# A change to a kernel

A Trainium2 kernel in Tile for eight cores. Each change is traced through the code before it is run; then its result is given, and at the end why.

## The inputs

From the reference program:

~~~python
D_MODEL = 1024
BATCH = 1
SEQ = 1024
DEPTH = 1
D_RNN = D_MODEL
RG_HEADS = 4
RG_BLOCK = D_RNN // RG_HEADS
RG_C = 8.0
CONV4_WIDTH = 4
D_CONV = D_MODEL
CONV3_WIDTH = 3
D_FF = ((8 * D_MODEL + 3 * 256 - 1) // (3 * 256)) * 256
PLE_DIM = 256
EPS = 1e-6
IN_SPLITS = (D_RNN, D_RNN, D_CONV, D_CONV, D_CONV, D_MODEL, D_MODEL)
W_IN = sum(IN_SPLITS)
IN_OFFSETS = tuple(int(v) for v in np.cumsum(IN_SPLITS)[:-1])
kernel_name = "hybrid_rglru_shortconv_block"
_drawn_inputs = setup_float32
def setup_float32(seed: int = 0) -> dict:
    key = jax.random.key(0)
    ks = jax.random.split(key, 20)
    def nrm(k, shape, fan_in):
        return jax.random.normal(k, shape, jnp.float32) * (fan_in ** -0.5)
    def gain(k, shape):
        return 1.0 + 0.05 * jax.random.normal(k, shape, jnp.float32)
    def bias(k, shape):
        return 0.02 * jax.random.normal(k, shape, jnp.float32)
    x = jax.random.normal(ks[0], (BATCH, SEQ, D_MODEL), jnp.float32)
    p = jax.random.normal(ks[1], (DEPTH, BATCH, SEQ, PLE_DIM), jnp.float32)
    g_mix = gain(ks[2], (DEPTH, D_MODEL))
    w_in = nrm(ks[3], (DEPTH, D_MODEL, W_IN), D_MODEL)
    conv4_w = nrm(ks[4], (DEPTH, CONV4_WIDTH, D_RNN), CONV4_WIDTH)
    conv4_b = bias(ks[5], (DEPTH, D_RNN))
    w_rg_r = nrm(ks[6], (DEPTH, RG_HEADS, RG_BLOCK, RG_BLOCK), RG_BLOCK)
    b_rg_r = bias(ks[7], (DEPTH, RG_HEADS, RG_BLOCK))
    w_rg_i = nrm(ks[8], (DEPTH, RG_HEADS, RG_BLOCK, RG_BLOCK), RG_BLOCK)
    b_rg_i = bias(ks[9], (DEPTH, RG_HEADS, RG_BLOCK))
    a_c = jax.random.uniform(ks[10], (DEPTH, D_RNN), jnp.float32, minval=0.9, maxval=0.999)
    a0 = a_c ** (1.0 / RG_C)
    lru_lambda = jnp.log(a0) - jnp.log1p(-a0)
    conv3_w = nrm(ks[11], (DEPTH, CONV3_WIDTH, D_CONV), CONV3_WIDTH)
    w_out = nrm(ks[12], (DEPTH, D_MODEL, D_MODEL), D_MODEL)
    g_ffn = gain(ks[13], (DEPTH, D_MODEL))
    w_gate_up = nrm(ks[14], (DEPTH, D_MODEL, 2 * D_FF), D_MODEL)
    w_down = nrm(ks[15], (DEPTH, D_FF, D_MODEL), D_FF)
    g_ple = gain(ks[16], (DEPTH, D_MODEL))
    w_ple_gate = nrm(ks[17], (DEPTH, D_MODEL, D_MODEL), D_MODEL)
    w_ple = nrm(ks[18], (DEPTH, PLE_DIM, D_MODEL), PLE_DIM)
    g_final = gain(ks[19], (D_MODEL,))
    return {"x": x, "p": p, "g_mix": g_mix, "w_in": w_in, "conv4_w": conv4_w,
            "conv4_b": conv4_b, "w_rg_r": w_rg_r, "b_rg_r": b_rg_r, "w_rg_i": w_rg_i,
            "b_rg_i": b_rg_i, "lru_lambda": lru_lambda, "conv3_w": conv3_w, "w_out": w_out,
            "g_ffn": g_ffn, "w_gate_up": w_gate_up, "w_down": w_down, "g_ple": g_ple,
            "w_ple_gate": w_ple_gate, "w_ple": w_ple, "g_final": g_final}
def setup_float32(seed=0):
    import zlib
    import numpy as np
    out = dict(_drawn_inputs(seed))
    spreads = {}
    factors = {'b_rg_r': 62.554, 'b_rg_i': 38.711, 'g_ple': 7.587}
    for name, (base, spread) in spreads.items():
        noise = np.random.default_rng([zlib.crc32(name.encode()), seed]).standard_normal(out[name].shape)
        drawn = base * np.exp(spread * noise) if base else spread * noise
        out[name] = __import__('jax').numpy.asarray(drawn.astype(out[name].dtype))
    for name, factor in factors.items():
        out[name] = (out[name] * factor).astype(out[name].dtype)
    return out
def setup_inputs():
    return {k: jnp.asarray(v).astype(jnp.bfloat16) for k, v in setup_float32(0).items()}
~~~

## The kernel

This version passes the check below. Lines that stand in the diff are not repeated here, as marked.

~~~python
# ... lines 1 to 3 stand in the diff
F32 = mybir.dt.float32
ALU = mybir.AluOpType
ACT = mybir.ActivationFunctionType
ET = mybir.EngineType
EPS = 1e-6
GROUPS = [list(range(8))]
HALF = 512
TOK = 64
FFH = 1408
CHUNKS = ((0, 512), (512, 512), (1024, 384))
def input_shard_spec():
    own = ("core_a", "core_b", "hbm")
    return {
        "w_rg_r": (None, None, None, "hbm"),
        "w_rg_i": (None, None, None, "hbm"),
        "b_rg_r": (None, ("core_a", "core_b"), "hbm"),
        "b_rg_i": (None, ("core_a", "core_b"), "hbm"),
        "lru_lambda": (None, own),
        "conv3_w": (None, None, own),
    }
def kernel(tc, ins, outs):
    nc = tc.nc
# ... lines 26 to 59 stand in the diff
        p1 = ppool.enter_context(tc.sbuf_pool(name="p1", bufs=1))
        queue = []
        def ld(out, in_, depth=4):
            q = sp.dma_start(out=out, in_=in_)
            if len(queue) >= depth:
                tc.add_manual_dep(
                    q.ins, queue[-depth].ins.name,
                    mybir.DependencyInfo(mybir.DependencyClass.Sync, mybir.DependencyReason.DATA),
                    reason="bound the loads in flight")
            queue.append(q)
        x_ap = ins["x"][0]
        xraw = {}
# ... lines 72 to 90 stand in the diff
            win[name] = p1.tile([128, 8, 128], BF, name="win_" + name)
            ld(win[name][:], w_in[:, :, bass.ds(idx * 128 + blk * 1024, 128)])
# ... lines 93 to 107 stand in the diff
        xs = []
        for s in range(2):
            t = cpool.tile([128, 512], BF, name=f"xs{s}")
            for c in range(2):
                ld(t[c * 64:(c + 1) * 64, :],
                   x_ap[bass.ds(pid * TOK + s * HALF, TOK), c * 512:(c + 1) * 512])
            xs.append(t)
# ... lines 115 to 196 stand in the diff
            for kk in range(2):
                k = kp * 2 + kk
                for i in range(4):
                    pe.transpose(tp[:, kk, i * 128:(i + 1) * 128], xn[i][:, k * 128:(k + 1) * 128], ident[:])
            for kk in range(2):
                k = kp * 2 + kk
                if kk == 0:
                    act.activation(xT[h][:, k, :], tp[:, kk, :], ACT.Copy, scale=gmix(k))
                else:
                    dve.tensor_scalar(xT[h][:, k, :], tp[:, kk, :], gmix(k), None, op0=ALU.mult)
        def block(h, name):
            ps = mm_tile("ps" + name)
            for k in range(8):
                pe.matmul(ps[:], win[name][:, k, :], xT[h][:, k, :], start=(k == 0), stop=(k == 7))
            return ps
        def conv4(h, name):
            lo = h * 512
            b = buf[name]
# ... lines 215 to 242 stand in the diff
                pe.matmul(pr_[:], wrg[:, gi, 1, :], xco[:], start=True, stop=False)
                pe.matmul(pr_[:], wrg[:, gi, 0, :], xcw[:], start=False, stop=True)
# ... lines 245 to 293 stand in the diff
            dve.scalar_tensor_tensor(e2[:], tG[:], 1.0, yc[:], op0=ALU.add, op1=ALU.mult)
            m = p1.tile([128, 512], BF, name="m", tag="m", bufs=2)
            dve.tensor_tensor(m[:], e1[:], e2[:], op=ALU.add)
            mT = spool.tile([128, 8, TOK], BF, name="mT")
            with tc.collective(replica_groups=GROUPS, shared_outs=[mT[:]], sems=1, stream=f"a{h}") as co:
                (rem,) = co.sems
                n = co.remote_dma_broadcast_einops(mT[:], m[:], remote_sem=rem,
# ... lines 301 to 355 stand in the diff
            nb = ln // 128
            tp = tp_tile("tpa", [128, 4, 2, TOK])
            for j in range(nb):
                pe.transpose(tp[:, j, :, :], av[:, j * 128:(j + 1) * 128], ident[:])
            j0 = off // 128
            dve.tensor_copy(aTs[s][:, j0:j0 + nb, :, :], tp[:, 0:nb, :, :])
        psd = {}
        def down(s, lo, hi):
            if lo == 0:
                psd[s] = aux_tile("psd")
            for kk in range(lo, hi):
                for c in range(2):
# ... lines 368 to 391 stand in the diff
                n = co.remote_dma_broadcast_einops(ev, ob[:], remote_sem=rem, repeat="R p f -> S p R f")
                co.wait_inc(rem, n, acquire=[ev])
# ... lines 394 to 408 stand in the diff
        avs = {}
        for s in range(2):
            for ci in range(3):
                avs[s, ci] = late.tile([128, CHUNKS[ci][1]], BF, name=f"av{s}{ci}")
            aTs[s] = late.tile([128, 11, 2, TOK], BF, name=f"aT{s}")
        wd = late.tile([128, 22, 1024], BF, name="wd")
        wpg = late.tile([128, 8, 1024], BF, name="wpg")
# ... lines 416 to 421 stand in the diff
            ld(wd[:, q, :], wd_v[:, q, :])
        ld(wpl[:], ins["w_ple"][0].rearrange("(k p) c -> p k c", p=128))
        wpg_v = ins["w_ple_gate"][0].rearrange("(k p) c -> p k c", p=128)
# ... lines 425 to 437 stand in the diff
        act_T(1, 0)
        gu_chunk(1, 2)
        act_T(1, 1)
        down(0, 0, 22)
        act_T(1, 2)
        tpp = tp_tile("tpp", [128, 2, 2, TOK])
# ... lines 444 to 459 stand in the diff
~~~

## The check

Each version is built for the chip and then run in the instruction-level simulator with its race detector on. The run must end, and the outputs must be finite and agree with the reference within bounds. A version can fail by a data race, a semaphore race, a deadlock, NaN or inf, wrong values, a read of memory that it has not written, or a refusal by the build. The simulator fills memory that was never written with NaN and refuses most reads of bytes that still belong to an earlier tile. Tile gives a tile its slot at its first write; tiles of one tag take their slots in the order in which the code first writes them, while other ready work may be reordered; a deadlock over slots is found when the kernel is built.

## Change 1, to the kernel above

~~~diff
--- before.py
+++ after.py
@@ -1,3 +1,4 @@
+from contextlib import ExitStack
 from concourse import mybir, bass
 from concourse.masks import make_identity
 BF = mybir.dt.bfloat16
@@ -26,34 +27,32 @@
     pe, act, dve, pool, sp = nc.tensor, nc.scalar, nc.vector, nc.gpsimd, nc.sync
     pid = sp.partition_id()
     oth = (pid // 2) * 2 + (pid + 1) % 2
-    from contextlib import ExitStack
     with ExitStack() as es:
         cpool = es.enter_context(tc.sbuf_pool(name="const", bufs=1))
         wpool = es.enter_context(tc.sbuf_pool(name="wts", bufs=1))
         spool = es.enter_context(tc.sbuf_pool(name="stream", bufs=2))
         psum = es.enter_context(tc.psum_pool(name="psum", bufs=1))
-        es.enter_context(tc.manual_schedule(engines={ET.PE, ET.Activation, ET.SP}))
+        es.enter_context(tc.manual_schedule(engines={ET.PE, ET.Activation, ET.SP, ET.DVE}))
         def mm_tile(name):
             return psum.tile([128, 512], F32, name=name, tag="mm", bufs=4)
         def aux_tile(name):
             return psum.tile([128, 512], F32, name=name, tag="aux", bufs=2)
         def tp_tile(name, shape):
             return psum.tile(shape, BF, name=name, tag="tp", bufs=2)
+        rowsA = cpool.tile([16, 128], BF, name="rowsA")
+        dve.memset(rowsA[:], 0.0)
+        rowsB = cpool.tile([16, 128], BF, name="rowsB")
+        dve.memset(rowsB[:], 0.0)
+        rowsC = cpool.tile([32, 128], BF, name="rowsC")
+        dve.memset(rowsC[:], 0.0)
+        expo = cpool.tile([128, 2], F32, name="expo")
+        dve.memset(expo[:], -0.5)
+        mone = cpool.tile([128, 1], F32, name="mone")
+        dve.memset(mone[:], -1.0)
         ident = cpool.tile([128, 128], BF, name="ident")
         make_identity(nc, ident[:])
         pair = cpool.tile([128, 128], F32, name="pair")
-        expo = cpool.tile([128, 4], F32, name="expo")
-        dve.memset(expo[:], -0.5)
         dve.memset(pair[:], 0.0)
-        for a in range(2):
-            for b in range(2):
-                dve.tensor_scalar(
-                    pair[a * 64:(a + 1) * 64, b * 64:(b + 1) * 64],
-                    ident[a * 64:(a + 1) * 64, a * 64:(a + 1) * 64],
-                    1.0, None, op0=ALU.mult)
-        rows = cpool.tile([32, 128], BF, name="rows")
-        dve.memset(rows[:], 0.0)
-        cols = cpool.tile([128, 32], F32, name="cols")
         wout = wpool.tile([128, 8, 1024], BF, name="wout")
         wgu = wpool.tile([128, 8, 5632], BF, name="wgu")
         ppool = es.enter_context(ExitStack())
@@ -72,19 +71,15 @@
         def load_x(tt):
             xraw[tt] = p1.tile([128, 1024], BF, name=f"xraw{tt}", tag="xraw", bufs=4)
             ld(xraw[tt][:], x_ap[tt * 128:(tt + 1) * 128, :])
-        act.dma_start(out=rows[0:8, :], in_=ins["g_mix"][0].rearrange("(k p) -> k p", p=128))
-        for tt in range(4):
+        load_x(0)
+        act.dma_start(out=rowsA[0:8, :], in_=ins["g_mix"][0].rearrange("(k p) -> k p", p=128))
+        act.dma_start(out=rowsA[8:9, :], in_=ins["lru_lambda"][:, :])
+        for tt in range(1, 4):
             load_x(tt)
-        act.dma_start(out=rows[18:19, :], in_=ins["b_rg_r"][0])
-        act.dma_start(out=rows[19:20, :], in_=ins["b_rg_i"][0])
-        gpid = pool.partition_id()
-        goth = (gpid // 2) * 2 + (gpid + 1) % 2
-        pool.dma_start(out=rows[8:12, :], in_=ins["conv4_w"][0][:, bass.ds(gpid * 128, 128)])
-        pool.dma_start(out=rows[12:16, :], in_=ins["conv4_w"][0][:, bass.ds(goth * 128, 128)])
-        pool.dma_start(out=rows[16:17, :], in_=ins["conv4_b"][:, bass.ds(gpid * 128, 128)])
-        pool.dma_start(out=rows[17:18, :], in_=ins["conv4_b"][:, bass.ds(goth * 128, 128)])
-        pool.dma_start(out=rows[20:21, :], in_=ins["lru_lambda"][:, :])
-        pool.dma_start(out=rows[21:24, :], in_=ins["conv3_w"][0])
+        sp.dma_start(out=rowsB[0:4, :], in_=ins["conv4_w"][0][:, bass.ds(pid * 128, 128)])
+        sp.dma_start(out=rowsB[4:8, :], in_=ins["conv4_w"][0][:, bass.ds(oth * 128, 128)])
+        sp.dma_start(out=rowsB[8:9, :], in_=ins["conv4_b"][:, bass.ds(pid * 128, 128)])
+        sp.dma_start(out=rowsB[9:10, :], in_=ins["conv4_b"][:, bass.ds(oth * 128, 128)])
         win = {}
         w_in = ins["w_in"][0].rearrange("(k p) c -> p k c", p=128)
         def load_win(name, blk, idx):
@@ -93,15 +88,17 @@
         load_win("Xo", 0, oth)
         load_win("Xw", 0, pid)
         load_win("C", 3, pid)
+        load_x(4)
+        load_x(5)
         load_win("X3", 4, pid)
+        load_x(6)
+        load_x(7)
         wrg = p1.tile([128, 2, 2, 128], BF, name="wrg")
         for gi, nm in enumerate(("w_rg_r", "w_rg_i")):
             flat = ins[nm][0].rearrange("h i j -> (h i) j")
             ld(wrg[:, gi, 0, :], flat[bass.ds(pid * 128, 128), :])
             ld(wrg[:, gi, 1, :], flat[bass.ds(oth * 128, 128), :])
         load_win("Y", 1, pid)
-        for tt in range(4, 8):
-            load_x(tt)
         load_win("B", 2, pid)
         load_win("GR", 5, pid)
         load_win("GC", 6, pid)
@@ -115,82 +112,88 @@
         w_out_v = ins["w_out"][0].rearrange("(k p) c -> p k c", p=128)
         for q in range(8):
             ld(wout[:, q, :], w_out_v[:, q, :])
-        gB = {}
-        for nm, ap in (("g_ffn", ins["g_ffn"][0]), ("g_ple", ins["g_ple"][0]), ("g_final", ins["g_final"])):
-            gB[nm] = cpool.tile([128, 512], BF, name=nm + "_b")
-            for c in range(2):
-                ld(gB[nm][c * 64:(c + 1) * 64, :], ap[c * 512:(c + 1) * 512].partition_broadcast(64))
+        pr = cpool.tile([128, 256], BF, name="pr")
+        for s in range(2):
+            ld(pr[s * 64:(s + 1) * 64, :], ins["p"][0, 0][bass.ds(pid * TOK + s * HALF, TOK), :])
         wgu_v = ins["w_gate_up"][0].rearrange("(k p) c -> p k c", p=128)
         for off, ln in CHUNKS:
             for base in (0, FFH, 2 * FFH, 3 * FFH):
                 for kh in range(4):
                     sl = slice(kh * 2, kh * 2 + 2)
                     ld(wgu[:, sl, base + off:base + off + ln], wgu_v[:, sl, base + off:base + off + ln])
-        pr = cpool.tile([128, 256], BF, name="pr")
-        for s in range(2):
-            ld(pr[s * 64:(s + 1) * 64, :], ins["p"][0, 0][bass.ds(pid * TOK + s * HALF, TOK), :])
-        tpr = tp_tile("tpr", [128, 32])
-        pe.transpose(tpr[:], rows[:], ident[0:32, 0:32])
-        dve.tensor_copy(cols[:], tpr[:])
-        gmix = lambda k: cols[:, k:k + 1]
-        w4 = {"Xw": [cols[:, 8 + i:9 + i] for i in range(4)], "Xo": [cols[:, 12 + i:13 + i] for i in range(4)]}
-        b4 = {"Xw": cols[:, 16:17], "Xo": cols[:, 17:18]}
-        w3 = [cols[:, 21 + i:22 + i] for i in range(3)]
-        hb = cpool.tile([128, 2], F32, name="hb")
-        dve.tensor_scalar(hb[:], cols[:, 18:20], 0.5, None, op0=ALU.mult)
-        cc = cpool.tile([128, 2], F32, name="cc")
-        def decay():
-            lam = cols[:, 20:21]
-            lt = cpool.tile([128, 8], F32, name="lt")
-            dve.tensor_scalar(lt[:, 0:1], lam, -1.0, None, op0=ALU.mult)
-            dve.tensor_tensor(lt[:, 1:2], lam, lt[:, 0:1], op=ALU.min)
-            act.activation(lt[:, 2:3], lt[:, 1:2], ACT.Exp)
-            dve.tensor_scalar(lt[:, 3:4], lt[:, 2:3], 1.0, None, op0=ALU.add)
-            act.activation(lt[:, 4:5], lt[:, 3:4], ACT.Ln)
-            l2 = cpool.tile([128, 4], F32, name="l2")
-            dve.tensor_scalar(lt[:, 5:6], lt[:, 3:4], -1.0, 1e-30, op0=ALU.add, op1=ALU.max)
-            dve.reciprocal(lt[:, 6:7], lt[:, 5:6])
-            dve.tensor_tensor(l2[:, 0:1], lt[:, 4:5], lt[:, 6:7], op=ALU.mult)
-            dve.tensor_scalar(l2[:, 1:2], lt[:, 3:4], 1.0, None, op0=ALU.is_equal)
-            dve.tensor_tensor(l2[:, 0:1], l2[:, 0:1], l2[:, 1:2], op=ALU.add)
-            dve.tensor_tensor(l2[:, 2:3], l2[:, 0:1], lt[:, 2:3], op=ALU.mult)
-            dve.tensor_scalar(l2[:, 3:4], lt[:, 0:1], 0.0, None, op0=ALU.max)
-            dve.tensor_tensor(lt[:, 7:8], l2[:, 2:3], l2[:, 3:4], op=ALU.add)
-            dve.tensor_scalar(cc[:, 0:1], lt[:, 7:8], -4.0, None, op0=ALU.mult)
-            dve.tensor_scalar(cc[:, 1:2], lt[:, 7:8], 4.0, None, op0=ALU.mult)
+        gfin = cpool.tile([128, 512], BF, name="gfin")
+        for c in range(2):
+            ld(gfin[c * 64:(c + 1) * 64, :], ins["g_final"][c * 512:(c + 1) * 512].partition_broadcast(64))
         buf = {nm: p1.tile([128, 3 + 1024], BF, name="raw" + nm) for nm in ("Xw", "Xo")}
         vbuf = p1.tile([128, 2 + 1024], BF, name="vbuf")
         for t, n in ((buf["Xw"], 3), (buf["Xo"], 3), (vbuf, 2)):
             dve.memset(t[:, 0:n], 0.0)
-        hlast = cpool.tile([128, 1], F32, name="hlast")
-        dve.memset(hlast[:], 0.0)
+        hzero = cpool.tile([128, 1], F32, name="hzero")
+        dve.memset(hzero[:], 0.0)
+        hprev = [hzero[:]]
         def ft(name):
-            return p1.tile([128, 512], F32, name=name, tag="f", bufs=6)
+            return p1.tile([128, 512], F32, name=name, tag="f", bufs=5)
         def bt(name):
-            return p1.tile([128, 512], BF, name=name, tag="b", bufs=10)
-        xT = {}
-        xns = {}
-        def front_norm(h):
-            xT[h] = p1.tile([128, 8, 512], BF, name=f"xT{h}")
-            xn = xns[h] = []
-            for g in range(2):
-                ms = p1.tile([128, 2], F32, name="ms", tag="ms", bufs=4)
-                me = p1.tile([128, 2], F32, name="me", tag="me", bufs=4)
-                rs = p1.tile([128, 2], F32, name="rs", tag="rs", bufs=4)
-                for i in range(2):
-                    xr = xraw[h * 4 + g * 2 + i]
-                    sq = p1.tile([128, 1024], BF, name="xn", tag="xn", bufs=4)
-                    xn.append(sq)
-                    if i == 0 or h == 1:
-                        act.activation(sq[:], xr[:], ACT.Square, scale=1.0 / 32, accum_out=ms[:, i:i + 1])
-                    else:
-                        dve.scalar_tensor_tensor(sq[:], xr[:], 1.0 / 1024, xr[:], op0=ALU.mult, op1=ALU.mult,
-                                                 accum_out=ms[:, 1:2])
-                pool.tensor_scalar(me[:], ms[:], EPS, None, op0=ALU.add)
-                pool.tensor_tensor(rs[:], me[:], expo[:, 0:2], op=ALU.pow)
-                for i in range(2):
-                    t = xn[g * 2 + i]
-                    dve.tensor_scalar(t[:], xraw[h * 4 + g * 2 + i][:], rs[:, i:i + 1], None, op0=ALU.mult)
+            return p1.tile([128, 512], BF, name=name, tag="b", bufs=7)
+        colsA = cpool.tile([128, 16], F32, name="colsA")
+        colsB = cpool.tile([128, 16], F32, name="colsB")
+        colsC = cpool.tile([128, 32], F32, name="colsC")
+        def columns(rows, cols, n):
+            t = tp_tile("tpr", [128, n])
+            pe.transpose(t[:], rows[:], ident[0:n, 0:n])
+            dve.tensor_copy(cols[:], t[:])
+        gmix = lambda k: colsA[:, k:k + 1]
+        lam = colsA[:, 8:9]
+        w4 = {"Xw": [colsB[:, i:i + 1] for i in range(4)], "Xo": [colsB[:, 4 + i:5 + i] for i in range(4)]}
+        b4 = {"Xw": colsB[:, 8:9], "Xo": colsB[:, 9:10]}
+        hb = cpool.tile([128, 2], F32, name="hb")
+        w3 = [colsC[:, 2 + i:3 + i] for i in range(3)]
+        gcol = {"g_ffn": colsC[:, 5:13].rearrange("p (c j) -> p j c", c=2),
+                "g_ple": colsC[:, 13:21].rearrange("p (c j) -> p j c", c=2)}
+        lt = cpool.tile([128, 8], F32, name="lt")
+        l2 = cpool.tile([128, 4], F32, name="l2")
+        cc = cpool.tile([128, 2], F32, name="cc")
+        def decay_exp():
+            dve.tensor_scalar(lt[:, 0:1], lam, -1.0, None, op0=ALU.mult)
+            dve.tensor_tensor(lt[:, 1:2], lam, lt[:, 0:1], op=ALU.min)
+            act.activation(lt[:, 2:3], lt[:, 1:2], ACT.Exp)
+        def decay_ln():
+            dve.tensor_scalar(lt[:, 3:4], lt[:, 2:3], 1.0, None, op0=ALU.add)
+            act.activation(lt[:, 4:5], lt[:, 3:4], ACT.Ln)
+        def decay_end():
+            pool.tensor_scalar(lt[:, 5:6], lt[:, 3:4], -1.0, 1e-30, op0=ALU.add, op1=ALU.max)
+            pool.tensor_tensor(lt[:, 6:7], lt[:, 5:6], mone[:], op=ALU.pow)
+            pool.tensor_tensor(l2[:, 0:1], lt[:, 4:5], lt[:, 6:7], op=ALU.mult)
+            pool.tensor_scalar(l2[:, 1:2], lt[:, 3:4], 1.0, None, op0=ALU.is_equal)
+            pool.tensor_tensor(l2[:, 0:1], l2[:, 0:1], l2[:, 1:2], op=ALU.add)
+            pool.tensor_tensor(l2[:, 2:3], l2[:, 0:1], lt[:, 2:3], op=ALU.mult)
+            pool.tensor_scalar(l2[:, 3:4], lt[:, 0:1], 0.0, None, op0=ALU.max)
+            pool.tensor_tensor(lt[:, 7:8], l2[:, 2:3], l2[:, 3:4], op=ALU.add)
+            pool.tensor_scalar(cc[:, 0:1], lt[:, 7:8], -4.0, None, op0=ALU.mult)
+            pool.tensor_scalar(cc[:, 1:2], lt[:, 7:8], 4.0, None, op0=ALU.mult)
+        xT, xns, rss = {}, {}, {}
+        def front_sq(h, g, all_act):
+            if g == 0:
+                xT[h] = p1.tile([128, 8, 512], BF, name=f"xT{h}")
+                xns[h] = []
+            ms = p1.tile([128, 2], F32, name="ms", tag="ms", bufs=4)
+            me = p1.tile([128, 2], F32, name="me", tag="me", bufs=4)
+            rss[h, g] = p1.tile([128, 2], F32, name="rs", tag="rs", bufs=4)
+            for i in range(2):
+                xr = xraw[h * 4 + g * 2 + i]
+                sq = p1.tile([128, 1024], BF, name="xn", tag="xn", bufs=4)
+                xns[h].append(sq)
+                if i == 0 or all_act:
+                    act.activation(sq[:], xr[:], ACT.Square, scale=1.0 / 32, accum_out=ms[:, i:i + 1])
+                else:
+                    dve.scalar_tensor_tensor(sq[:], xr[:], 1.0 / 1024, xr[:], op0=ALU.mult, op1=ALU.mult,
+                                             accum_out=ms[:, i:i + 1])
+            pool.tensor_scalar(me[:], ms[:], EPS, None, op0=ALU.add)
+            pool.tensor_tensor(rss[h, g][:], me[:], expo[:, 0:2], op=ALU.pow)
+        def front_scale(h, g):
+            for i in range(2):
+                dve.tensor_scalar(xns[h][g * 2 + i][:], xraw[h * 4 + g * 2 + i][:], rss[h, g][:, i:i + 1], None,
+                                  op0=ALU.mult)
         def front_T(h, kp):
             xn = xns[h]
             tp = tp_tile("tp", [128, 2, 512])
@@ -215,28 +218,37 @@
             a0 = ft("cva")
             dve.tensor_scalar(a0[:], b[:, lo:lo + 512], w4[name][0], b4[name], op0=ALU.mult, op1=ALU.add)
             for j in range(1, 4):
-                a1 = ft("cvb") if j < 3 else p1.tile([128, 512], BF, name="xc" + name, tag="xc" + name, bufs=2)
+                a1 = ft("cvb") if j < 3 else p1.tile([128, 512], BF, name="xc" + name, tag="xc" + name, bufs=1)
                 dve.scalar_tensor_tensor(a1[:], b[:, lo + j:lo + j + 512], w4[name][j], a0[:],
                                          op0=ALU.mult, op1=ALU.add)
                 a0 = a1
             return a0
-        mTs, ms_ = {}, {}
-        def half(h, after_x3, after_rg, after_b, after_gr):
+        mTs = {}
+        def half(h, hook):
             lo = h * 512
             ps = block(h, "Xo")
             act.copy(buf["Xo"][:, 3 + lo:3 + lo + 512], ps[:])
+            hook("Xo")
             ps = block(h, "Xw")
             act.copy(buf["Xw"][:, 3 + lo:3 + lo + 512], ps[:])
-            if h == 0:
-                decay()
             xco = conv4(h, "Xo")
+            hook("Xw")
             xcw = conv4(h, "Xw")
             psC = block(h, "C")
             cC = bt("cC")
             act.copy(cC[:], psC[:])
+            hook("C")
             psX = block(h, "X3")
             dve.tensor_tensor(vbuf[:, 2 + lo:2 + lo + 512], cC[:], psX[:], op=ALU.mult)
-            after_x3()
+            s0 = p1.tile([128, 512], F32, name="s0", tag="s0", bufs=1)
+            pool.tensor_scalar(s0[:], vbuf[:, lo:lo + 512], w3[0], None, op0=ALU.mult)
+            s1 = p1.tile([128, 512], F32, name="s1", tag="s1", bufs=1)
+            pool.tensor_scalar(s1[:], vbuf[:, lo + 1:lo + 513], w3[1], None, op0=ALU.mult)
+            s2 = p1.tile([128, 512], F32, name="s2", tag="s2", bufs=1)
+            pool.tensor_scalar(s2[:], vbuf[:, lo + 2:lo + 514], w3[2], None, op0=ALU.mult)
+            pool.tensor_tensor(s2[:], s2[:], s1[:], op=ALU.add)
+            pool.tensor_tensor(s2[:], s2[:], s0[:], op=ALU.add)
+            hook("X3")
             pg = []
             for gi in range(2):
                 pr_ = aux_tile("rg")
@@ -245,49 +257,44 @@
                 pg.append(pr_)
             tr = ft("tr")
             act.activation(tr[:], pg[0][:], ACT.Tanh, bias=hb[:, 0:1], scale=0.5)
-            ti = bt("ti")
-            act.activation(ti[:], pg[1][:], ACT.Tanh, bias=hb[:, 1:2], scale=0.5)
-            a = ft("a")
+            a = p1.tile([128, 512], F32, name="a", tag="a", bufs=1)
             act.activation(a[:], tr[:], ACT.Exp, bias=cc[:, 0:1], scale=cc[:, 0:1])
             th = ft("th")
             act.activation(th[:], tr[:], ACT.Tanh, bias=cc[:, 1:2], scale=cc[:, 1:2])
+            ti = bt("ti")
+            act.activation(ti[:], pg[1][:], ACT.Tanh, bias=hb[:, 1:2], scale=0.5)
             a2 = ft("a2")
             dve.tensor_tensor(a2[:], a[:], a[:], op=ALU.mult)
             m2 = ft("m2")
             dve.scalar_tensor_tensor(m2[:], a2[:], 1.0, th[:], op0=ALU.add, op1=ALU.mult)
+            mu = ft("mu")
+            act.activation(mu[:], m2[:], ACT.Sqrt, scale=0.25)
             wi = ft("wi")
             dve.scalar_tensor_tensor(wi[:], ti[:], 1.0, xcw[:], op0=ALU.add, op1=ALU.mult)
             psY = block(h, "Y")
-            after_rg()
-            psB = block(h, "B")
-            mu = ft("mu")
-            act.activation(mu[:], m2[:], ACT.Sqrt, scale=0.25)
+            G = bt("G")
+            act.activation(G[:], psY[:], ACT.Gelu_apprx_tanh)
+            hook("Y")
             u = ft("u")
             dve.tensor_tensor(u[:], wi[:], mu[:], op=ALU.mult)
-            hs = ft("hs")
-            dve.tensor_tensor_scan(hs[:], a[:], u[:], hlast[:], op0=ALU.mult, op1=ALU.add)
+            hs = p1.tile([128, 512], F32, name="hs", tag="hs", bufs=1)
+            dve.tensor_tensor_scan(hs[:], a[:], u[:], hprev[0], op0=ALU.mult, op1=ALU.add)
             if h == 0:
-                dve.tensor_copy(hlast[:], hs[:, 511:512])
-            s0 = ft("s0")
-            dve.tensor_scalar(s0[:], vbuf[:, lo:lo + 512], w3[0], None, op0=ALU.mult)
-            s1 = ft("s1")
-            dve.scalar_tensor_tensor(s1[:], vbuf[:, lo + 1:lo + 513], w3[1], s0[:], op0=ALU.mult, op1=ALU.add)
-            s2 = ft("s2")
-            dve.scalar_tensor_tensor(s2[:], vbuf[:, lo + 2:lo + 514], w3[2], s1[:], op0=ALU.mult, op1=ALU.add)
+                hprev[0] = cpool.tile([128, 1], F32, name="hlast")[:]
+                dve.tensor_copy(hprev[0], hs[:, 511:512])
+            psB = block(h, "B")
+            hook("B")
+            gh = bt("gh")
+            dve.tensor_tensor(gh[:], G[:], hs[:], op=ALU.mult)
             yc = bt("yc")
             dve.tensor_tensor(yc[:], s2[:], psB[:], op=ALU.mult)
-            G = bt("G")
-            act.activation(G[:], psY[:], ACT.Gelu_apprx_tanh)
-            after_b()
             psR = block(h, "GR")
             tR = bt("tR")
             act.activation(tR[:], psR[:], ACT.Tanh, scale=0.5)
-            after_gr()
+            hook("GR")
             psG = block(h, "GC")
             tG = bt("tG")
             act.activation(tG[:], psG[:], ACT.Tanh, scale=0.5)
-            gh = bt("gh")
-            dve.tensor_tensor(gh[:], G[:], hs[:], op=ALU.mult)
             e1 = bt("e1")
             dve.scalar_tensor_tensor(e1[:], tR[:], 1.0, gh[:], op0=ALU.add, op1=ALU.mult)
             e2 = bt("e2")
@@ -301,55 +308,62 @@
                                                    rearrange="R p (S t) -> S p R t", sizes=dict(S=8))
                 co.wait_inc(rem, n, acquire=[mT[:]])
             mTs[h] = mT
-        sums = {}
-        def norm_a(s):
+        x1 = [spool.tile([128, 512], F32, name=f"x1_{s}", bufs=1) for s in range(2)]
+        xb = [spool.tile([128, 512], BF, name=f"xb_{s}", bufs=1) for s in range(2)]
+        r_ = {}
+        hTs, aTs = {}, {}
+        def stats_a(s):
             sq = spool.tile([128, 512], BF, name="sqs", tag="sqs", bufs=1)
-            sums[s] = spool.tile([128, 1], F32, name="ss", tag="ss", bufs=2)
-            act.activation(sq[:], x1[s][:], ACT.Square, accum_out=sums[s][:])
-        def norm_b(s, g, out):
+            ss = spool.tile([128, 1], F32, name="ss", tag="ss", bufs=2)
+            act.activation(sq[:], x1[s][:], ACT.Square, accum_out=ss[:])
+            return ss
+        def stats_b(ss, k, name):
             pm = aux_tile("pm")
-            pe.matmul(pm[:, 0:1], pair[:], sums[s][:], start=True, stop=True)
+            n = len(ss)
+            for i, t in enumerate(ss):
+                pe.matmul(pm[:, 0:1], pair[:], t, start=(i == 0), stop=(i == n - 1))
             me = spool.tile([128, 1], F32, name="mes", tag="mes", bufs=2)
-            dve.tensor_scalar(me[:], pm[:, 0:1], 1.0 / 1024, EPS, op0=ALU.mult, op1=ALU.add)
-            r = spool.tile([128, 1], F32, name="r", tag="r", bufs=2)
+            dve.tensor_scalar(me[:], pm[:, 0:1], k / 1024, k * EPS, op0=ALU.mult, op1=ALU.add)
+            r = cpool.tile([128, 1], F32, name=name)
             pool.tensor_tensor(r[:], me[:], expo[:, 0:1], op=ALU.pow)
-            dve.scalar_tensor_tensor(out[:], x1[s][:], r[:], gB[g][:], op0=ALU.mult, op1=ALU.mult)
-        hns = {}
-        def norm_h(s, g):
-            hns[s] = spool.tile([128, 512], BF, name="hn", tag="hn", bufs=2)
-            norm_b(s, g, hns[s])
-        def norm_T(s):
+            return r
+        def hidden_T(s, g):
             tp = tp_tile("tph", [128, 4, 2, TOK])
             for j in range(4):
-                pe.transpose(tp[:, j, :, :], hns[s][:, j * 128:(j + 1) * 128], ident[:])
+                pe.transpose(tp[:, j, :, :], xb[s][:, j * 128:(j + 1) * 128], ident[:])
             hTs[s] = spool.tile([128, 4, 2, TOK], BF, name="hT", tag="hT", bufs=2)
-            dve.tensor_copy(hTs[s][:], tp[:])
+            dve.tensor_tensor(hTs[s][:], tp[:], gcol[g].unsqueeze(3).to_broadcast([128, 4, 2, TOK]), op=ALU.mult)
         def colmm(ps, k_pairs, ln=512):
             n = len(k_pairs)
             for i, (lhsT, ra, rb) in enumerate(k_pairs):
                 pe.matmul(ps[0:64, :ln], lhsT, ra, start=(i == 0), stop=(i == n - 1))
                 pe.matmul(ps[64:128, :ln], lhsT, rb, start=(i == 0), stop=(i == n - 1))
-        x1, hTs, aTs = {}, {}, {}
+        sums = {}
         def w_out_stage(s):
             ps = aux_tile("pso")
             colmm(ps, [(mTs[s][:, k, :], wout[:, k, 0:512], wout[:, k, 512:1024]) for k in range(8)])
-            t = spool.tile([128, 512], F32, name="x1", tag="x1", bufs=2)
-            dve.scalar_tensor_tensor(t[:], ps[:], 0.5, xs[s][:], op0=ALU.mult, op1=ALU.add)
-            x1[s] = t
-            norm_a(s)
-        def gu_chunk(s, ci):
+            dve.scalar_tensor_tensor(xb[s][:], ps[:], 0.5, xs[s][:], op0=ALU.mult, op1=ALU.add)
+            dve.scalar_tensor_tensor(x1[s][:], ps[:], 0.5, xs[s][:], op0=ALU.mult, op1=ALU.add)
+            sums[s] = stats_a(s)
+        pss = {}
+        def gu_mm(s, ci, up):
             off, ln = CHUNKS[ci]
             hT = hTs[s]
-            pss = []
-            for base in (0, 2 * FFH):
-                ps = mm_tile("gu")
-                colmm(ps, [(hT[:, k % 4, k // 4, :], wgu[:, k, base + off:base + off + ln],
-                            wgu[:, k, base + FFH + off:base + FFH + off + ln]) for k in range(8)], ln)
-                pss.append(ps)
+            base = 2 * FFH * up + off
+            ps = mm_tile("gu")
+            colmm(ps, [(hT[:, k % 4, k // 4, :], wgu[:, k, base:base + ln],
+                        wgu[:, k, base + FFH:base + FFH + ln]) for k in range(8)], ln)
+            pss[s, ci, up] = ps
+        def gu_act(s, ci):
+            ln = CHUNKS[ci][1]
             sl = sls[ci % 2]
-            act.activation(sl[:, :ln], pss[0][:, :ln], ACT.Silu)
-            av = avs[s, ci]
-            dve.tensor_tensor(av[:, :ln], sl[:, :ln], pss[1][:, :ln], op=ALU.mult)
+            act.activation(sl[:, :ln], pss[s, ci, 0][:, :ln], ACT.Silu, scale=r_[s][:])
+            dve.scalar_tensor_tensor(avs[s, ci][:, :ln], pss[s, ci, 1][:, :ln], r_[s][:], sl[:, :ln],
+                                     op0=ALU.mult, op1=ALU.mult)
+        def gu_chunk(s, ci):
+            gu_mm(s, ci, 0)
+            gu_mm(s, ci, 1)
+            gu_act(s, ci)
         def act_T(s, ci):
             av = avs[s, ci]
             off, ln = CHUNKS[ci]
@@ -368,24 +382,37 @@
                     pe.matmul(psd[s][c * 64:(c + 1) * 64, :], aTs[s][:, kk % 11, kk // 11, :],
                               wd[:, kk, c * 512:(c + 1) * 512], start=(kk == 0), stop=(kk == 21))
             if hi == 22:
-                dve.tensor_tensor(x1[s][:], x1[s][:], psd[s][:], op=ALU.add)
-                norm_a(s)
-        psps = {}
+                dve.tensor_tensor(xb[s][:], psd[s][:], x1[s][:], op=ALU.add)
+                dve.tensor_tensor(x1[s][:], psd[s][:], x1[s][:], op=ALU.add)
+                sums[s] = stats_a(s)
         def ple_p(s):
-            psps[s] = mm_tile("psp")
-            colmm(psps[s], [(pT[:, k, s, :], wpl[:, k, 0:512], wpl[:, k, 512:1024]) for k in range(2)])
+            ps = mm_tile("psp")
+            colmm(ps, [(pT[:, k, s, :], wpl[:, k, 0:512], wpl[:, k, 512:1024]) for k in range(2)])
+            act.activation(pps[s][:], ps[:], ACT.Copy, scale=0.5)
+        def ple_q(s):
+            pool.tensor_tensor(x1[s][:], x1[s][:], pps[s][:], op=ALU.add)
         def ple(s):
-            psz = mm_tile("psz")
             hT = hTs[s]
-            colmm(psz, [(hT[:, k % 4, k // 4, :], wpg[:, k, 0:512], wpg[:, k, 512:1024]) for k in range(8)])
-            tg = tgs[s]
-            act.activation(tg[:], psz[:], ACT.Tanh, scale=0.5)
-            dve.scalar_tensor_tensor(tg[:], tg[:], 1.0, psps[s][:], op0=ALU.add, op1=ALU.mult)
-            dve.scalar_tensor_tensor(x1[s][:], tg[:], 0.5, x1[s][:], op0=ALU.mult, op1=ALU.add)
-            norm_a(s)
-        def emit(s):
+            ss = []
+            for f in range(2):
+                sl = slice(f * 256, f * 256 + 256)
+                psz = mm_tile("psz")
+                colmm(psz, [(hT[:, k % 4, k // 4, :], wpg[:, k, f * 256:f * 256 + 256],
+                             wpg[:, k, 512 + f * 256:768 + f * 256]) for k in range(8)], 256)
+                tg = tgs[s][:, sl]
+                act.activation(tg, psz[:, 0:256], ACT.Tanh, scale=r_[s][:])
+                dve.tensor_tensor(tg, tg, pps[s][:, sl], op=ALU.mult)
+                dve.tensor_tensor(x1[s][:, sl], tg, x1[s][:, sl], op=ALU.add)
+                sq = spool.tile([128, 512], BF, name="sqs", tag="sqs", bufs=1)
+                st = late.tile([128, 1], F32, name=f"st{s}{f}")
+                act.activation(sq[:, 0:256], x1[s][:, sl], ACT.Square, accum_out=st[:])
+                ss.append(st[:])
+            dve.tensor_tensor(x1[s][:], x1[s][:], gfin[:], op=ALU.mult)
+            return ss
+        def emit(s, ss):
+            r = stats_b(ss, 1.0, f"rf{s}")
             ob = obs[s]
-            norm_b(s, "g_final", ob)
+            dve.tensor_scalar(ob[:], x1[s][:], r[:], None, op0=ALU.mult)
             ev = wout[:, :, s * 512:(s + 1) * 512]
             with tc.collective(replica_groups=GROUPS, shared_outs=[ev], sems=1, stream=f"o{s}") as co:
                 (rem,) = co.sems
@@ -394,15 +421,52 @@
             o_v = outs[0][0].rearrange("(s r t) (c f) -> s c t r f", s=2, r=8, c=2)
             for c in range(2):
                 (sp if c == 0 else act).dma_start(out=o_v[s, c], in_=ev[c * 64:(c + 1) * 64])
-        nop = lambda: None
-        front_norm(0)
+        columns(rowsA, colsA, 16)
+        front_sq(0, 0, False)
+        decay_exp()
+        front_sq(0, 1, False)
+        decay_ln()
+        front_scale(0, 0)
+        front_scale(0, 1)
+        decay_end()
+        pool.dma_start(out=rowsC[0:1, :], in_=ins["b_rg_r"][0])
+        pool.dma_start(out=rowsC[1:2, :], in_=ins["b_rg_i"][0])
+        pool.dma_start(out=rowsC[2:5, :], in_=ins["conv3_w"][0])
+        pool.dma_start(out=rowsC[5:13, :], in_=ins["g_ffn"][0].rearrange("(k p) -> k p", p=128))
+        pool.dma_start(out=rowsC[13:21, :], in_=ins["g_ple"][0].rearrange("(k p) -> k p", p=128))
         for kp in range(4):
             front_T(0, kp)
-        half(0, after_x3=lambda: front_norm(1), after_rg=nop,
-             after_b=lambda: (front_T(1, 0), front_T(1, 1)),
-             after_gr=lambda: (front_T(1, 2), front_T(1, 3)))
-        half(1, after_x3=lambda: w_out_stage(0), after_rg=lambda: norm_h(0, "g_ffn"),
-             after_b=nop, after_gr=lambda: norm_T(0))
+        columns(rowsB, colsB, 16)
+        def hook0(at):
+            if at == "Xo":
+                for a in range(2):
+                    for b in range(2):
+                        dve.tensor_copy(pair[a * 64:(a + 1) * 64, b * 64:(b + 1) * 64],
+                                        ident[a * 64:(a + 1) * 64, a * 64:(a + 1) * 64])
+            elif at == "Xw":
+                front_sq(1, 0, True)
+            elif at == "C":
+                front_sq(1, 1, True)
+                columns(rowsC, colsC, 32)
+                dve.tensor_scalar(hb[:], colsC[:, 0:2], 0.5, None, op0=ALU.mult)
+            elif at == "X3":
+                front_scale(1, 0)
+                front_scale(1, 1)
+            elif at == "B":
+                front_T(1, 0)
+                front_T(1, 1)
+            elif at == "GR":
+                front_T(1, 2)
+                front_T(1, 3)
+        def hook1(at):
+            if at == "X3":
+                w_out_stage(0)
+            elif at == "Y":
+                r_[0] = stats_b([sums[0][:]], 1.0, "r0")
+            elif at == "GR":
+                hidden_T(0, "g_ffn")
+        half(0, hook0)
+        half(1, hook1)
         ppool.close()
         late = es.enter_context(tc.sbuf_pool(name="late", bufs=1, reuse_waits="tile"))
         sls = [late.tile([128, 512], BF, name=f"sl{i}") for i in range(2)]
@@ -416,6 +480,7 @@
         wpl = late.tile([128, 2, 1024], BF, name="wpl")
         pT = late.tile([128, 2, 2, TOK], BF, name="pT")
         tgs = [late.tile([128, 512], F32, name=f"tg{s}") for s in range(2)]
+        pps = [late.tile([128, 512], F32, name=f"pp{s}") for s in range(2)]
         obs = [late.tile([128, 512], BF, name=f"ob{s}") for s in range(2)]
         wd_v = ins["w_down"][0].rearrange("(k p) c -> p k c", p=128)
         for q in range(22):
@@ -425,13 +490,15 @@
         for q in range(8):
             ld(wpg[:, q, :], wpg_v[:, q, :])
         gu_chunk(0, 0)
+        gu_mm(0, 1, 0)
         w_out_stage(1)
-        gu_chunk(0, 1)
+        gu_mm(0, 1, 1)
+        gu_act(0, 1)
+        hidden_T(1, "g_ffn")
         act_T(0, 0)
-        norm_h(1, "g_ffn")
+        r_[1] = stats_b([sums[1][:]], 1.0, "r1")
         gu_chunk(0, 2)
         act_T(0, 1)
-        norm_T(1)
         gu_chunk(1, 0)
         act_T(0, 2)
         gu_chunk(1, 1)
@@ -444,16 +511,17 @@
         for k in range(2):
             pe.transpose(tpp[:, k, :, :], pr[:, k * 128:(k + 1) * 128], ident[:])
         dve.tensor_copy(pT[:], tpp[:])
-        down(1, 0, 6)
-        norm_h(0, "g_ple")
-        down(1, 6, 16)
-        norm_T(0)
-        down(1, 16, 22)
+        down(1, 0, 10)
+        r_[0] = stats_b([sums[0][:]], 4.0, "h0")
+        hidden_T(0, "g_ple")
+        down(1, 10, 22)
         ple_p(0)
-        ple(0)
-        norm_h(1, "g_ple")
+        ple_q(0)
         ple_p(1)
-        norm_T(1)
-        ple(1)
-        emit(0)
-        emit(1)
+        f0 = ple(0)
+        hidden_T(1, "g_ple")
+        ple_q(1)
+        r_[1] = stats_b([sums[1][:]], 4.0, "h1")
+        f1 = ple(1)
+        emit(0, f0)
+        emit(1, f1)
~~~

### Trace

1. The diff in order, without judgement.
 - `manual_schedule` gains `ET.DVE`, so DVE follows the order of the code.
 - `rows`/`cols` become `rowsA/B/C` and `colsA/B/C`; `mone` is added; the `pair` copies move to `hook0("Xo")`.
 - The `xraw` loads 4 to 7 move forward on SP. `gB` becomes `gfin`, and `pr` moves earlier.
 - In p1: `f` goes from 6 to 5, `b` from 10 to 7, `xc` from 2 to 1; `s0,s1,s2,a,hs` get their own slots.
 - `decay` splits, and its tail goes to pool. `half` takes one `hook`.
 - `xb`, `x1`, `hidden_T`, `stats_a`, `stats_b` replace the norms; the factor `r` moves after the matmuls.
 - `gu_chunk` splits; `ple` runs in two column halves with `pps`, `st` and pool's `ple_q`; the final order changes.

2. Rows and columns. `rowsA` 0-7 is g_mix and row 8 is lambda. `rowsB` 0-3 and 4-7 are conv4 and rows 8, 9 its biases. `rowsC` 0, 1 are gate biases, 2-4 conv3, 5-12 g_ffn, 13-20 g_ple. `colsA[:, 8:9]`, `colsB[:, 4 + i:5 + i]`, `colsC[:, 2 + i:3 + i]` and the `5:13`, `13:21` views agree. All rows are memset in full before the DMAs. Does a reader of `colsC` come too early? `hook("C")` transposes it and makes `hb`; `s0` and `tr` follow. Closed.

3. Could SP block on `load_x(4)`? It reuses the slot of `xraw0`, released after `front_scale(0, 0)`. That needs loads 0 and 1, `expo` and pool's `rss`; none needs a later SP load. `load_x(6)` likewise waits for `front_scale(0, 1)`. The `rowsB` loads stand before `load_win`. No cycle.

4. Slots of `f`, five. A half writes cva,cvb,cvb,cva,cvb,cvb,tr,th,a2,m2,mu,wi,u (0-12). `mu` (10) waits for 5, read by the last conv step; `wi` (11) for `tr`, read by `a` and `th`; `u` (12) for `th`, read by `m2`. In half 1, 13 waits for `a2` and 17 for `u`, both read earlier. For `b`, seven: cC,ti,G,gh,yc,tR,tG,e1,e2; `e1` waits for `cC`, `e2` for `ti`, both long read. The single slots `a`, `hs`, `s0`-`s2`, `xc` wait only for readers of half 0. No cycle.

5. PSUM. `mm`: Xo,Xw,C,X3 fill four; Y waits for the copy of Xo, GC for the `vbuf` product. `aux`: rg,rg | pso,rg,rg,pm | pso,pm,psd,psd,pm,pm,pm,pm. The first late `psd` waits for pso, the second for pm r1; pm h0 waits for `psd[0]`, read in `down(0,0,22)`; `psd[1]` is read at `hi == 22`, before pm h1. `tp` tiles are each drained before the second next. Banks: 4+2+2 = 8. The `colmm` groups lie in partitions 0-63 and 64-127, separate quadrants, so `start` in one does not clear the other, as the Trainium skill's page "PSUM — Partial Sum Buffer" gives the zero region.

6. DVE order. Early: the colsA copy, square, `decay_exp`, square, `decay_ln`, scales. ACT order Square, Exp, Square, Ln matches. In half 0 `front_scale(1, *)` stands after X3 and needs only ACT squares issued at Xw and C. In `hook("B")` the transposes follow. No ACT/DVE/PE cycle is found.

7. Arithmetic. `pair[k,m]` is 1 when k and m agree mod 64, so `pm` is the token's sum in both halves. Silu takes `scale=r`, up takes `r`, and g is folded into `hT` by column 5+4c+j, the order that `"p (c j) -> p j c"` gives. For PLE, k=4 gives r/2, so tanh(z r/2)·pps + pps with pps = p/2 is p·sigmoid. `r_[0]` is replaced only after the last `gu_act(0, 2)`; `r_[1]` after `gu_chunk(1, 2)`. `ple_q` follows `stats_a` and adds before `ple` reads `x1`. The final squares precede the product with `gfin`. Values agree.

8. Legality. Pool touches only SBUF. `hidden_T` has one PSUM input, three free dimensions per operand (steps 1, 4, 0 for g). `mone` is memset before `pow`, and lt5 is at least 1e-30, so the power is finite. Closed.

9. Space, phase p1, per partition with each tile rounded up to 32 B. wts: 16384 + 90112 = 106496. const: rows 768, expo and mone 64, ident 256, pair 512, xs 2048, pr 512, gfin 1024, cols 256, hzero, hb, lt, l2, cc, hlast 192, six `r` 192: 5824. stream: mT 2048, x1 4096, xb 2048, sqs 1024, hT 2048, ss and mes 128: 11392. p1: win 16384, xraw 8192, xT 16384, wrg 1024, raw 4160, vbuf 2080, f 10240, b 7168, xn 8192, xc 2048, m 2048, five singles 10240, ms/me/rs 384: 88544. Total 212256. The Trainium skill's SBUF page gives about 208 KiB, 212992 B (224 less 16 of descriptor scratch). It fits by 736 B.

10. Does phase late fit too? sls 2048, av 5632, aT 5632, wd 45056, wpg 16384, wpl 4096, pT 512, tgs 4096, `pps` 4096, obs 2048, four `st` 128: 89728. It replaces p1 above the same three pools: 106496 + 5824 + 11392 + 89728 = 213440, which is 448 B over 212992. The passing version had 106496 + 6976 + 11456 + 85504 = 210432, 2560 B under. So `pps` and `st` cross the limit after the savings in const.

11. How firm is that? The small tiles ([128,1] to [128,8]) account for the rounding: unrounded, const loses 340 B, stream 112 and `st` 112, giving 212876, which fits by 116 B. The rounding to 32 B per partition is the allocator's stated rule, and with it the total does not fit. The limit itself is quoted as approximate, so the finding is probable, not certain.

12. Weighing. No slot cycle, unwritten read or wrong factor was found. The one fault is the late pool, 448 B above the usable SBUF, which a build would meet before any run. If the true limit is slightly looser, the version should pass, its riskiest new access being pool's `x1` update in `ple_q`, ordered after the square by the tracked tile dependency. The forecast is a refusal for space, with considerable doubt.

Verdict before the run: the build refuses it (chance of passing: 45 in 100).

### Result

The version was refused by the build.

~~~text
ValueError: Not enough space for pool "late" with 87.625 kb per partition, max_allocated=0 in MemoryType.SB. There was 87.03125 kb per partition left
Pool allocated at kernel.py:548
~~~

## Trying a fix

Step 10 found it: `late` asks for 87.625 kb, exactly its 89728 B, and 87.03125 kb (89120 B) were left, so 608 B are missing. A repair must free them; `obs` (2048 B) can go, since `xb[s]` is dead after `hidden_T(s, "g_ple")`.

~~~diff
--- before.py
+++ after.py
@@ -412,5 +412,5 @@
         def emit(s, ss):
             r = stats_b(ss, 1.0, f"rf{s}")
-            ob = obs[s]
+            ob = xb[s]
             dve.tensor_scalar(ob[:], x1[s][:], r[:], None, op0=ALU.mult)
             ev = wout[:, :, s * 512:(s + 1) * 512]
@@ -482,5 +482,4 @@
         tgs = [late.tile([128, 512], F32, name=f"tg{s}") for s in range(2)]
         pps = [late.tile([128, 512], F32, name=f"pp{s}") for s in range(2)]
-        obs = [late.tile([128, 512], BF, name=f"ob{s}") for s in range(2)]
         wd_v = ins["w_down"][0].rearrange("(k p) c -> p k c", p=128)
         for q in range(22):
~~~

Without the two `obs` tiles `late` needs 87680 B, 1440 B under the 89120 B left. `xb[s]` has the same shape and dtype, and its last readers, the transposes of `hidden_T(s, "g_ple")`, precede the product in `emit` and are tracked. The send from it is tracked as it was from `ob`, and no value changes. The refusal hid everything after allocation, so a fault in slot order, operand legality or bounds elsewhere in the change remains the main risk. Chance of passing: 82 in 100.

The patched version passed the check.

The run confirms that freeing 2048 B lets `late` fit and that the reused tile passes the check; it does not prove the 1440 B margin to the byte, and the patched version was not run on a chip. The cure adds no order that matters: the product in `emit` already needs the `x1` that `ple` makes from the transposed hidden. `sls[s]`, dead after `gu_act(1, 2)`, could have served as `ob` too.

## Why change 1 failed

Pool p1 is closed first, so `late` competes only with `wts`, `const` and `stream`: those four together must stay within the usable SBUF, for which the Trainium skill's SBUF page gives about 208 KiB.

The passing kernel's `late` held 85504 B. `pps` and the four `st` tiles add 4224 B, while the trims in `const` and `stream` free only 1216 B. The lighter `late` had protected these lines.

On a chip. The build refuses this version, so no program exists and nothing reaches a chip.

The trace in hindsight. The forecast was right, by the right cause; step 10 decided it.

Step 10's "448 B over 212992" and step 12's "448 B above the usable SBUF" are false as the shortfall, which is 608 B: the printed pools leave 160 B more under 212992 B than the build reported, and the printed code does not say where those bytes go. For the same reason step 9's "fits by 736 B" overstates the margin: 88544 B against 89120 B is 576 B. Step 10's "2560 B under" and step 11's "fits by 116 B" rest on the same 212992 B. With 160 B less, the unrounded 212876 B would be 44 B over, and the passing version would be 2400 B under if it loses the same bytes.

Step 3's list of needs is incomplete, though its conclusion stands: with DVE in code order, `front_scale(0, 0)` also waits behind the DVE square of `xraw3` in `front_sq(0, 1, False)`, whose load still precedes `load_x(4)` on SP. Step 6's "needs only ACT squares" is incomplete in the same way: `front_scale(1, *)` reads `rss`, which pool makes from those squares. That adds no cycle, since the pool work needs only the squares and `expo`.

The result settles step 11's doubt about rounding, since the size reported for `late` matches with 32 B rounding, and step 12's about a looser limit: it was tighter. Steps 3 to 7 found no slot cycle or wrong factor; the patched version's pass agrees.

To carry over. When a change adds tiles to a late pool, add up that pool with the pools still open beside it, in bytes rounded to 32 per tile, apart from the pool it replaces; treat a margin of a few hundred bytes under the approximate 208 KiB as undecided.
